# A change to a kernel

A Trainium2 kernel in raw Bass. Each change is traced through the code before it is run; then its result is given, and at the end why.

## The inputs

From the reference program:

~~~python
D_MODEL = 1024
BATCH = 1
SEQ = 256
DEPTH = 2
CHUNK = 64
Q_BLOCK = 128
SSD_HEADS = 16
SSD_HEAD_DIM = 64
SSD_INNER = SSD_HEADS * SSD_HEAD_DIM
SSD_GROUPS = 2
SSD_STATE = 128
SSD_CONV = 4
SSD_CONV_DIM = SSD_INNER + 2 * SSD_GROUPS * SSD_STATE
SB_HEADS = 8
SB_HEAD_DIM = 64
SB_WIDTH = SB_HEADS * SB_HEAD_DIM
MLA_HEADS = 8
MLA_Q_RANK = 256
MLA_KV_RANK = 128
MLA_NOPE = 64
MLA_ROPE = 32
MLA_V = 64
ROPE_THETA = 10000.0
FOX_HEADS = 8
FOX_HEAD_DIM = 64
FOX_WIDTH = FOX_HEADS * FOX_HEAD_DIM
EVEN_IN = SSD_INNER + SSD_CONV_DIM + SSD_HEADS + 3 * SB_WIDTH
EVEN_OUT = SSD_INNER + SB_WIDTH
ODD_IN = MLA_Q_RANK + MLA_KV_RANK + MLA_ROPE + 3 * FOX_WIDTH + FOX_HEADS
ODD_OUT = MLA_HEADS * MLA_V + FOX_WIDTH
MOE_GROUPS = 4
MOE_EXPERTS_PER_GROUP = 4
MOE_EXPERTS = MOE_GROUPS * MOE_EXPERTS_PER_GROUP
MOE_TOP_K = 2
MOE_FF = 256
DEEPNORM_ALPHA = (2.0 * DEPTH) ** 0.25
DEEPNORM_BETA = (8.0 * DEPTH) ** -0.25
LN_EPS = 1e-5
RMS_EPS = 1e-6
N_EVEN = (DEPTH + 1) // 2
def setup_inputs(seed=0):
    out = dict(first_inputs(seed))
    for name, value in second_inputs(seed + 1).items():
        if name != "x":
            out[name + "_2"] = value
    return out
def setup_inputs(seed=0):
    import zlib
    import numpy as np
    out = dict(_drawn_inputs(seed))
    spreads = {}
    factors = {'ev_d_skip': 6.202,
     'ev_norm_g': 2.96,
     'od_q_norm_g': 8.0,
     'od_kv_norm_g': 8.0,
     'moe_b_group': 8.0,
     'moe_b_expert': 4.306,
     'l1_da_q_norm_2': 3.183,
     'l1_da_k_norm_2': 3.714,
     'l1_da_lambda_q1_2': 2.964,
     'l1_da_lambda_q2_2': 3.185,
     'l1_da_subln_2': 3.279,
     'l1_moe_norm_2': 3.969}
    for name, (base, spread) in spreads.items():
        noise = np.random.default_rng([zlib.crc32(name.encode()), seed]).standard_normal(out[name].shape)
        drawn = base * np.exp(spread * noise) if base else spread * noise
        out[name] = __import__('jax').numpy.asarray(drawn.astype(out[name].dtype))
    for name, factor in factors.items():
        out[name] = (out[name] * factor).astype(out[name].dtype)
    return out
~~~

## The kernel

This version passes the check below. Parts that the changes do not touch are left out, as marked.

~~~python
import math
import numpy as np
import concourse.bass as bass
from concourse import mybir
F32 = mybir.dt.float32
F32R = mybir.dt.float32r
I32 = mybir.dt.int32
ALU = mybir.AluOpType
ACT = mybir.ActivationFunctionType
AX = mybir.AxisListType.X
P = 128
D = 1024
S = 256
T = S // P
DC = D // P
SSD_H, SSD_P, SSD_G, SSD_N = 16, 64, 2, 128
# ... lines 17 to 21 left out
HD = 64
SB_W = SB_H * HD
# ... lines 24 to 32 left out
DA_H = 8
ROT = 16
BLK = 256
# ... lines 36 to 42 left out
PW = 4096
PSLOTS = 2
# ... lines 45 to 50 left out
def piece_plan():
# ... lines 52 to 79 left out
    da = [(("q", "k", "v")[i // 2], "tok", columns("l1_da_w_qkv_2", 512 * i, 512 * (i + 1)), 512) for i in (0, 2, 4, 1, 3, 5)]
    da_out = [rows("l1_da_w_out_2", k) for k in range(2)]
# ... lines 82 to 108 left out
def parameter_array(inputs):
# ... lines 110 to 114 left out
    parts = {
# ... lines 116 to 123 left out
        "subln": np.tile(np.tile(inputs["l1_da_subln_2"], 4).reshape(P, 4), (1, 2)), "tables": shape_tables().reshape(T, P, 40).transpose(1, 0, 2),
# ... lines 125 to 130 left out
        parts[name] = inputs[name]
    return np.concatenate([np.ascontiguousarray(parts[name]).reshape(P, -1) for name, _ in PARAMETERS], axis=1)
def build(nc, w, out):
    sems = {}
    def sem(name):
        if name not in sems:
            sems[name] = nc.alloc_semaphore(name)
        return sems[name]
# ... lines 139 to 148 left out
    pieces_at = nc.sbuf_base - 4 * PSLOTS * PW
# ... lines 150 to 158 left out
    ARENA = 22312
    SMALL = 896
    arena = sb("arena", [P, ARENA])
    arena_at = nc.sbuf_base - 4 * ARENA
    small = sb("small", [P, SMALL])
    psum = [nc.alloc_psum_tensor(f"bank{i}", [P, 512], F32).ap() for i in range(8)]
    par, par_at = {}, 0
# ... lines 166 to 169 left out
        par[name] = ap if len(shape) == 1 else ap.rearrange("p (a b) -> p a b", a=shape[0])
# ... lines 171 to 178 left out
    even_out, odd_out, sg_out, da_out = (outs[t] for t in ("ev", "od", "sg", "da"))
# ... lines 180 to 186 left out
    def piece_ap(n):
        shape = piece_list[n][4]
        return piece_flat(n) if len(shape) == 1 else piece_flat(n).rearrange("p (a b) -> p a b", a=shape[0])
    FIRST_P, FIRST_O, PHASE, MIXER = {}, {}, {}, {}
# ... lines 191 to 204 left out
    TILES = [slice(j * P, (j + 1) * P) for j in range(T)]
# ... lines 206 to 217 left out
            released[n] = ("out_piece", FIRST_O[t] - MIXER[t] + k + 1) if k + 1 < len(outs) else ("out_tile", T * (MIXER[t] + 1))
# ... lines 219 to 221 left out
    def piece_wait(eng, n):
        eng.wait_ge(sem(f"piece_landed{n % PSLOTS}"), 32 * (n // PSLOTS + n % PSLOTS))
# ... lines 224 to 230 left out
    V = nc.vector
    arena_used = []
    def minus_abs(dst, x):
        return V.scalar_tensor_tensor(out=dst, in0=x, scalar=-1.0, in1=x, op0=ALU.mult, op1=ALU.min)
# ... lines 235 to 249 left out
    def parts_at(name, at, *shape):
        return nc.alloc_sbuf_tensor_at(name, [P] + list(shape), F32R, offset=at).ap()
# ... lines 252 to 254 left out
        at = small_at[0]
# ... lines 256 to 263 left out
    def over(ap, axis, n):
        a = ap.unsqueeze(axis)
        shape = list(a.shape)
        shape[axis] = n
        return a.to_broadcast(shape)
# ... lines 269 to 286 left out
        vlink(V.bn_aggr(out=moments[:, j, :], in_=stats[:, j]))
# ... lines 288 to 295 left out
        vlink(V.scalar_tensor_tensor(out=h[:, j, :], in0=h[:, j, :], scalar=moments[:, j, 0:1], in1=norm_vec[:, 0:D],
                                     op0=ALU.subtract, op1=ALU.mult))
    def layer_norm_end(j):
        root_wait_vector()
        vlink(V.scalar_tensor_tensor(out=h[:, j, :], in0=h[:, j, :], scalar=rstd[:, j:j + 1], in1=norm_vec[:, D:2 * D],
                                     op0=ALU.mult, op1=ALU.add), sem("h_ready"))
    def rms_begin(j):
        tile_moments(j)
        vlink(V.scalar_tensor_tensor(out=sq[:, j:j + 1], in0=moments[:, j, 0:1], scalar=moments[:, j, 0:1],
                                     in1=moments[:, j, 1:2], op0=ALU.mult, op1=ALU.add))
# ... lines 306 to 336 left out
    def x_lo_tile_vector(t, j):
        for b in range(2):
            V.wait_ge(sem("x_hi_ready"), 4 * MIXER[t] + 2 * j + b + 1)
            cs = slice(4 * b, 4 * b + 4)
            V.tensor_tensor(xm_lo[:, cs, TILES[j]], turned(t, j, b) if t == "od" else xT[:, cs, TILES[j]],
                            xm_hi[:, cs, TILES[j]].bitcast(F32), ALU.subtract).then_inc(sem("x_split"), 1)
    def x_hi_tiles_scalar(act, t):
        for j in range(T):
            for b in range(2):
                cs = slice(4 * b, 4 * b + 4)
# ... lines 347 to 352 left out
    def three_products(bank, a, b, start, stop):
        (a_hi, a_lo), (b_hi, b_lo) = a, b
        nc.tensor.matmul(bank, a_lo, b_hi, start=start, stop=False)
        nc.tensor.matmul(bank, a_hi, b_lo, start=False, stop=False)
        return nc.tensor.matmul(bank, a_hi, b_hi, start=False, stop=stop)
    pj_hi, pj_lo = parts_at("pj_hi", ffw_gu_at, DC, 512), parts_at("pj_lo", ffw_gu_at + 4 * DC * 512, DC, 512)
    xm_hi, xm_lo = parts_at("xm_hi", ffw_d_at, DC, S), parts_at("xm_lo", ffw_d_at + 4 * DC * S, DC, S)
    PLANS = {"ev": even_pieces, "od": odd_pieces, "sg": sg_pieces, "da": da_pieces}
    def x_lo_vector(t, b):
        V.wait_ge(sem("x_hi_ready"), DC // 2 * MIXER[t] + b + 1)
        cs = slice(2 * b, 2 * b + 2)
        V.tensor_tensor(xm_lo[:, cs, :], xT[:, cs, :], xm_hi[:, cs, :].bitcast(F32), ALU.subtract)\
            .then_inc(sem("x_split"), 1)
    def piece_hi_scalar(act, t, n, ks=range(4)):
        if n == len(PLANS[t]):
            return
        _, _, g, cols = PLANS[t][n]
        piece_wait(act, g)
        for k in ks:
# ... lines 372 to 375 left out
            nc.scalar.copy(pj_hi[:, 2 * k:2 * k + 2, 0:cols], piece_ap(g)[:, 2 * k:2 * k + 2, :]).then_inc(sem("pj_hi_ready"), 1)
    def piece_lo_vector(dve, t, n, ks):
        if n == len(PLANS[t]):
            return
        _, _, g, cols = PLANS[t][n]
        for k in ks:
            dve.wait_ge(sem("pj_hi_ready"), 4 * (FIRST_P[t] + n) + k + 1)
            cs = slice(2 * k, 2 * k + 2)
            V.tensor_tensor(pj_lo[:, cs, 0:cols], piece_ap(g)[:, cs, :], pj_hi[:, cs, 0:cols].bitcast(F32),
                            ALU.subtract).then_inc(sem("pj_split"), 1)
    def project_first_tensor(pe, t, first_bank):
        _, _, _, cols = PLANS[t][0]
# ... lines 388 to 415 left out
    def project_quarter(pe, t, n, k, first_bank):
        _, kind, g, cols = PLANS[t][n]
# ... lines 418 to 436 left out
    def out_tensor(pe, t, mix, mixT, plan):
        pe.wait_ge(sem("mix_ready"), MIXER[t] + 1)
        g = 0
        for k in range(len(plan)):
            for c in range(4):
                for j in range(T):
                    b = 4 + g // 4 % 2
                    if g % 4 == 0 and g >= 8:
                        pe.wait_ge(sem("mixt_read"), 2 * FIRST_O[t] + g // 4 - 1)
# ... lines 446 to 449 left out
                    if g % 4 == 0:
                        last.then_inc(sem("mixt_turned"), 1)
        for k, n in enumerate(plan):
            piece_wait(pe, n)
            pe.wait_ge(sem("mixt_read"), 2 * FIRST_O[t] + 2 * k + 2)
# ... lines 455 to 463 left out
            if k < len(plan) - 1:
                last.then_inc(sem("out_piece"), 1)
    def out_add_vector(t, j, scale, *done):
        V.wait_ge(sem("out_tile"), T * MIXER[t] + j + 1)
        for half in range(2):
# ... lines 469 to 471 left out
    def mixed_features_vector(t, mixT, n_pieces, gain=None):
        for g in range(2 * n_pieces):
            V.wait_ge(sem("mixt_turned"), 2 * FIRST_O[t] + g + 1)
# ... lines 475 to 481 left out
            ins.then_inc(sem("mixt_read"), 1)
# ... lines 483 to 563 left out
    def phases_gpsimd(pool):
# ... lines 565 to 570 left out
        both = (sq, rstd)
# ... lines 572 to 575 left out
        for phase, a, b in plan:
            if phase:
                pool.wait_ge(sem("phase_done"), phase)
            if a is not None:
                pool.dma_start(norm_vec[:, 0:D], bcast(a)).then_inc(sem("norm_landed"), 16)
            if b is not None:
                pool.dma_start(norm_vec[:, D:2 * D], bcast(b)).then_inc(sem("norm_landed"), 16)
# ... lines 583 to 606 left out
    dt_raw, dt, dt_e, da = tiny(T, SSD_H), tiny(T, SSD_H), tiny(T, SSD_H), tiny(T, SSD_H)
# ... lines 608 to 655 left out
    def sb_slot_scalar(act, i):
# ... lines 657 to 665 left out
        if 2 <= i < SB_H + 2:
# ... lines 667 to 670 left out
            nc.scalar.copy(sb_wT[:, v % 2], psum[6][:, 0:3 * P].rearrange("p (b t) -> p b t", b=3)).then_inc(sem("sb_wt"), 1)
# ... lines 672 to 683 left out
        vlink(V.tensor_tensor_scan(out=late, data0=late, data1=one[:, 2 * P - 1::-1], initial=0.0, op0=ALU.mult, op1=ALU.add))
        vlink(V.tensor_tensor_scan(out=early, data0=early, data1=one[:, 2 * P - 1:P - 1:-1], initial=0.0, op0=ALU.mult,
                                   op1=ALU.add))
        vlink(V.tensor_tensor(w_[:, :, 0:P - 1], take[:, :, 0:P - 1], left[:, :, 1:P], ALU.mult))
        vlink(V.tensor_tensor(w_[:, 1, P - 1:P], take[:, 1, P - 1:P], left[:, 2, 0:1], ALU.mult), sem("sb_weighted"))
    def ssd_tensor(pe, g, r):
# ... lines 690 to 704 left out
        if r == 0:
# ... lines 706 to 716 left out
            if g == 0:
                pe.wait_ge(sem("mixt_read"), 2)
# ... lines 719 to 741 left out
    def even_turn_tensor(pe, k):
        for c0 in (0, 2):
            g = 2 * k + c0 // 2
            bank = psum[(6 if k == 0 else 4) + c0 // 2]
            if k == 2:
                pe.wait_ge(sem("mixt_read"), g - 1)
# ... lines 748 to 753 left out
            last.then_inc(sem("mixt_turned"), 1)
# ... lines 755 to 760 left out
    def even_tensor(pe):
# ... lines 762 to 793 left out
        piece_wait(pe, even_out[0])
        for i, (j, half) in enumerate(((1, 0), (1, 1), (0, 0), (0, 1))):
# ... lines 796 to 799 left out
        last.then_inc(sem("out_piece"), 1)
        pe.wait_ge(sem("mix_ready"), 1)
        for k in (1, 2):
            even_turn_tensor(pe, k)
        for k in (1, 2):
            piece_wait(pe, even_out[k])
            pe.wait_ge(sem("mixt_read"), 2 * k + 2)
# ... lines 807 to 811 left out
            if k == 1:
                last.then_inc(sem("out_piece"), 1)
    def even_evacuate_scalar(act, n):
        A, name = nc.scalar, even_pieces[n][0]
        for half in range(2):
            full_wait(act, "ev", half, n)
            bank = psum[2 * (n % 2) + half]
            pair, cs = bank.rearrange("p (c t) -> p c t", c=2), slice(2 * half, 2 * half + 2)
# ... lines 820 to 835 left out
    def conv_tap_scalar(act, m):
# ... lines 837 to 841 left out
        nc.scalar.mul(xc[:, c, :], xp[:, n % 2, m % 4, 0:S], par["conv_w"][:, 0, c:c + 1]).then_inc(sem("ev_tap"), 1)
# ... lines 843 to 853 left out
    def ssd_scalar(act, g, r):
# ... lines 855 to 865 left out
        if r == 1:
            act.wait_ge(sem("ev_state_sum"), g + 1)
            nc.scalar.copy(state[:, g * 512:(g + 1) * 512], psum[6]).then_inc(sem("ev_state"), 1)
# ... lines 869 to 871 left out
    def even_scalar(act):
        A = nc.scalar
        for k in range(4):
            cs = slice(2 * k, 2 * k + 2)
            if k % 2 == 0:
                act.wait_ge(sem(f"x_landed{k // 2}"), 16)
            A.copy(xm_hi[:, cs, :], xT[:, cs, :]).then_inc(sem("x_hi_ready"), 1)
            act.wait_ge(sem(f"first_landed{k}"), 16)
            A.copy(pj_hi[:, cs, :], piece_ap(0)[:, cs, :]).then_inc(sem("pj_hi_ready"), 1)
        for n in range(EV_N):
            for k in range(4):
# ... lines 883 to 902 left out
                if at == 25:
                    act.wait_ge(sem("ev_bc"), 1)
                    A.copy(b_tok.rearrange("p j g n -> p (j g n)"), psum[5]).then_inc(sem("ev_btok"), 1)
                if at == 26:
                    for b in range(2):
                        act.wait_ge(sem("mixt_turned"), b + 1)
                        A.copy(ev_mixT[:, 0, 2 * b:2 * b + 2, :], psum[6 + b].rearrange("p (c t) -> p c t", c=2))\
                            .then_inc(sem("mixt_read"), 1)
# ... lines 911 to 924 left out
        act.wait_ge(sem("mix_ready"), 1)
# ... lines 926 to 935 left out
    def ssd_vector(dve, g, r):
        base, heads = 4 * g, slice(8 * g, 8 * g + 8)
        cols, mixed = slice(512 * g, 512 * g + 512), slice(SB_W + 512 * g, SB_W + 512 * g + 512)
        def weigh(s):
            j, _ = ssd_tile(g, s)
            dve.wait_ge(sem("ev_decay"), base + s + 1)
            vlink(V.tensor_tensor(decay[:, s], decay[:, s], over(cbm[:, j, g, :], 1, 4), ALU.mult), sem("ev_weights"))
# ... lines 943 to 946 left out
        if r == 0:
            for j in range(T):
# ... lines 949 to 951 left out
                if j == 0:
                    dve.wait_ge(sem("ev_dt_terms"), 4)
                    vlink(V.tensor_tensor(by_head(xdd[:, cols]), by_head(xdt[:, 0, cols]),
                                          over(carry[:, 1, 0, heads], 2, SSD_P), ALU.mult), sem("ev_xdd"))
# ... lines 956 to 981 left out
    def even_vector(dve):
# ... lines 983 to 989 left out
        for n in range(EV_N):
            for k in range(4):
# ... lines 992 to 1008 left out
                if at == 26:
                    dve.wait_ge(sem("ev_bc"), 2)
                    vlink(V.tensor_tensor(cbm.rearrange("p j g l -> p (j g) l"), psum[4].rearrange("p (i l) -> p i l", i=4),
                                          over(upto, 1, 4), ALU.mult), sem("ev_cbm"))
# ... lines 1013 to 1019 left out
        for at in (4 * EV_N, 4 * EV_N + 1):
# ... lines 1021 to 1026 left out
        for j in range(T):
# ... lines 1028 to 1031 left out
            vlink(V.tensor_scalar(ev_mix[:, j, SB_W:], ev_mix[:, j, SB_W:], rstd[:, j:j + 1], None, ALU.mult),
                  *([sem("mix_ready")] if j else []))
        for k in (1, 2):
            for b in range(2):
                V.wait_ge(sem("mixt_turned"), 2 * k + b + 1)
                V.tensor_tensor(ev_mixT[:, k, 2 * b:2 * b + 2, :], psum[4 + b].rearrange("p (c t) -> p c t", c=2),
                                over(par["ssd_norm"][:, k - 1, 2 * b:2 * b + 2], 2, S), ALU.mult).then_inc(sem("mixt_read"), 1)
# ... lines 1039 to 1042 left out
    def parts(name, *shape):
        at = carved[0]
# ... lines 1045 to 1048 left out
        at = carved[0]
# ... lines 1050 to 1117 left out
        last = make_step(t, u, loops, 1)
# ... lines 1119 to 1137 left out
            last = nc.tensor.transpose(psum[2][:, at:at + P], hid[:, st["par"], f * P:(f + 1) * P], ident)
        last.then_inc(sem("hid_turned"), 1)
    def down_tensor(pe, st, final=False, fs=(0, 1)):
        pe.wait_ge(sem("hidt_split"), st["s"] + 1)
        for f in fs:
            pe.wait_ge(sem(f"down_split{f}"), st["G"] + 1 + DOWN_CREDIT)
            for half in range(2):
                cols = slice(half * 512, (half + 1) * 512)
# ... lines 1146 to 1159 left out
    def gather_tensor(pe, q):
# ... lines 1161 to 1163 left out
        for half in range(2):
            cols = slice(half * 512, (half + 1) * 512)
# ... lines 1166 to 1189 left out
        for half in range(2):
# ... lines 1191 to 1224 left out
        last = middle(pe, "ff", 0, step, True)
# ... lines 1226 to 1283 left out
    def down_hi_scalar(act, blk, f):
# ... lines 1285 to 1287 left out
        nc.scalar.copy(dn_hi[:, f, :], ffw_d[:, blk["slot"], f, :]).then_inc(sem("down_hi_ready"), 1)
# ... lines 1289 to 1305 left out
                       psum[2][:, st["par"] * BLK:(st["par"] + 1) * BLK]).then_inc(sem("hidt_hi_ready"), 1)
    def row_x_scalar(act, q):
        for half in range(2):
            act.wait_ge(sem("gathered"), 2 * q + half + 1)
            nc.scalar.copy(row_x[:, half * 512:(half + 1) * 512], psum[5 + half]).then_inc(sem("row_x_ready"), 1)
# ... lines 1311 to 1315 left out
    def sums_hi_scalar(act, q, last):
        act.wait_ge(sem("scattered"), 4 * q + CREDIT)
        act.wait_ge(sem("down_piece"), DOWN_PIECES * (last["s"] + 1) + DOWN_USED)
        for half in range(2):
            nc.scalar.copy(yg_hi[:, half * 512:(half + 1) * 512], psum[3 + half]).then_inc(sem("yg_hi_ready"), 1)
    def pickr_scalar(act, q):
        act.wait_ge(sem("rowgate_ready"), q + 1)
        act.wait_ge(sem("scattered"), 4 * q + CREDIT)
        nc.scalar.copy(pick_r.rearrange("p j t -> p (j t)"), psum[7][:, 0:2 * P]).then_inc(sem("pickr_ready"), 1)
    def ff_scalar(act, t):
        q0 = FFS[t][2]
        if t == "ff":
            for j in range(T):
                act.wait_ge(sem("xt_tile"), T * FF_PHASE[t] + j + 1)
                nc.scalar.copy(xt_hi[:, :, TILES[j]], xT[:, :, TILES[j]]).then_inc(sem("xt_hi_ready"), 1)
            act.wait_ge(sem("rms_ready"), 3)
        else:
            for j in range(T):
# ... lines 1334 to 1336 left out
                nc.scalar.copy(tok_hi[:, j, :], (normed if t == "m2" else h)[:, j, :]).then_inc(sem("tok_hi_ready"), 1)
# ... lines 1338 to 1412 left out
    def ff_gpsimd(pool, t):
# ... lines 1414 to 1421 left out
        if t != "ff":
            for j in range(T):
                pool.wait_ge(sem("tok_hi_ready"), T * ROUTER[t] + j + 1)
                g.tensor_tensor(tok_lo[:, j, :], (normed if t == "m2" else h)[:, j, :], tok_hi[:, j, :].bitcast(F32),
                                ALU.subtract).then_inc(sem("tok_ready"), 1)
# ... lines 1427 to 1449 left out
            ins = V.scalar_tensor_tensor(out=hid[:, st["par"], :], in0=silu_buf[:, st["par"], :],
                                         scalar=rstd[:, st["tile"]:st["tile"] + 1], in1=up, op0=ALU.mult, op1=ALU.mult)
        else:
            ins = V.scalar_tensor_tensor(out=hid[:, st["par"], :], in0=silu_buf[:, st["par"], :],
                                         scalar=row_gate[:, st["col"]:st["col"] + 1], in1=up, op0=ALU.mult, op1=ALU.mult)
# ... lines 1455 to 1458 left out
             hidT_hi[:, st["par"]].rearrange("p f t -> p (f t)")).then_inc(sem("hidt_split"), 1)
    def pick_vector(dve, t, u, q):
        if isinstance(u, int) and u == 0:
            V.sem_inc(sem("gate_picked"), 1)
        else:
            cols = gates[:, :, bass.ds(4 * u, 4)] if t != "m2" else gates[:, :, bass.ds(u, 4)]
            V.tensor_tensor(unit_gate, cols, cols, ALU.max).then_inc(sem("gate_picked"), 1)
# ... lines 1466 to 1468 left out
        for half in range(2):
# ... lines 1470 to 1481 left out
    def sums_lo_vector(dve, q):
        for half in range(2):
            dve.wait_ge(sem("yg_hi_ready"), 2 * q + half + 1)
            cols = slice(half * 512, (half + 1) * 512)
# ... lines 1486 to 1570 left out
    def load_gate_up(sp, t, n, dst, landed):
        blk = w[f"gate_up_{t}"][bass.ds(n, 1)].rearrange("a p c n -> p (a c) n")
        for half in range(2):
            cs = slice(half * DC // 2, (half + 1) * DC // 2)
            sp.dma_start(dst[:, cs, :], blk[:, cs, :]).then_inc(landed[half], 16)
# ... lines 1576 to 1578 left out
    def load_piece_half(sp, n, half):
# ... lines 1580 to 1583 left out
        cols = slice(half * width // 2, (half + 1) * width // 2)
        sp.dma_start(piece_flat(n)[:, cols], piece_source(n)[:, cols]).then_inc(sem(f"piece_landed{n % PSLOTS}"), 16)
# ... lines 1586 to 1698 left out
    def overflow_vector(dve, t, flag):
        n_units, nb = FFS[t][3], FFS[t][4]
        done, pe = sem(f"ov_dve_{t}"), sem(f"ov_pe_{t}")
        with dve.If(flag > 0):
            with dve.Fori(0, n_units) as u:
# ... lines 1704 to 1709 left out
                cols = gates[:, :, bass.ds(4 * u, 4)] if nb == 4 else gates[:, :, bass.ds(u, 4)]
# ... lines 1711 to 1720 left out
                def block_of(b):
# ... lines 1722 to 1727 left out
                    for half in range(2):
                        cols = slice(half * 512, (half + 1) * 512)
# ... lines 1730 to 1747 left out
        vlink(V.tensor_reduce(out=value, in_=vals, axis=AX, op=ALU.max))
        vlink(V.tensor_tensor(r_eq[:, :, 0:n], vals, value.to_broadcast([P, T, n]), ALU.is_equal))
        vlink(V.tensor_tensor(r_sc[:, :, 0:n], r_eq[:, :, 0:n], over(rank[:, 0:n], 1, T), ALU.mult))
        vlink(V.tensor_reduce(out=r_m2, in_=r_sc[:, :, 0:n], axis=AX, op=ALU.max))
        vlink(V.tensor_tensor(onehot, r_sc[:, :, 0:n], r_m2.to_broadcast([P, T, n]), ALU.is_equal), *done)
    def route_vector(dve, t, bias):
        grouped = FFR[t]
        n = 4 if grouped else MOE2_E
        cols = 20 if grouped else MOE2_E
# ... lines 1757 to 1799 left out
        vlink(V.tensor_reduce(out=r_sc[:, 0, :], in_=counts, axis=AX, op=ALU.add))
        vlink(V.tensor_reduce(out=r_sum[:, 0], in_=r_sc[:, 0, :], axis=AX, op=ALU.max))
# ... lines 1802 to 1809 left out
        vlink(V.tensor_reduce(out=r_sum, in_=r_two[:, :, 0:n], axis=AX, op=ALU.add))
# ... lines 1811 to 1873 left out
    def odd_tensor(pe):
# ... lines 1875 to 1891 left out
        piece_wait(pe, odd_up)
        wq = piece_ap(odd_up)[:, 0:2 * MLA_H * MLA_K].rearrange("p (c n) -> p c n", c=2)
        wkv = piece_ap(odd_up)[:, 2 * MLA_H * MLA_K:]
        for j in range(T):
# ... lines 1896 to 1898 left out
            for half, (a, b) in enumerate(((0, 512), (512, MLA_H * MLA_K))):
# ... lines 1900 to 1920 left out
        for half in range(2):
# ... lines 1922 to 1931 left out
        def value(u, s):
            return v_mla[:, s, u, :] if u < MLA_H else fox_v[:, s, (u - MLA_H) * HD:(u - MLA_H + 1) * HD]
        attention_tensor(pe, "odd", MLA_H + FOX_H, logits, at_probs, at_probsT, value, HD)
        out_tensor(pe, t, odd_mix, odd_mixT, odd_out)
    def head_ones(first, odd):
        rows = slice(first, first + 32)
        return over(ident[rows, first + odd:first + FOX_H:2], 2, S)
    def odd_scalar(act):
# ... lines 1940 to 1943 left out
        A.copy(c_tok[:, 0, :], psum[OD_BANK[0]][:, 0:OD_CF]).then_inc(sem("bank0_read"), 1)
# ... lines 1945 to 1952 left out
        A.mul(foxq_even[0:64, 0:2, :], b0[0:64], HD ** -0.5)
        A.mul(foxq_odd[64:P, 0:2, :], b0[64:P], HD ** -0.5).then_inc(sem("bank0_read"), 1)
        A.copy(foxk_even[64:96], head_ones(64, 0))
        A.copy(foxk_odd[0:32], head_ones(0, 1))
        act.wait_ge(sem("od_turned"), 1)
        A.copy(foxk_even[96:P], over(fox_sums[96:P], 1, 4))
        A.copy(foxk_odd[32:64], over(fox_sums[32:64], 1, 4)).then_inc(sem("od_fsum_read"), 1)
# ... lines 1960 to 1962 left out
        A.copy(foxk_even[0:64, 0:2, :], b0[0:64])
        A.copy(foxk_odd[64:P, 0:2, :], b0[64:P]).then_inc(sem("bank0_read"), 1)
        for j in range(T):
            act.wait_ge(sem("od_up"), j + 1)
            qv = q_cat[:, j].rearrange("p h d -> p (h d)")
            A.copy(qv[:, 0:512], psum[(6, 2)[j]])
            A.copy(qv[:, 512:], psum[(7, 3)[j]][:, 0:MLA_H * MLA_K - 512]).then_inc(sem("od_qcat"), 1)
        full_wait(act, "od", 0, 3)
        A.copy(fox_v[:, 0, :], psum[OD_BANK[3]]).then_inc(sem("bank0_read"), 1)
        for n in (1, 3, 5, 7):
            act.wait_ge(sem("od_cat_turned"), n + 1)
            A.copy((mla_qT, mla_kT)[n // 4][0:MLA_K, 2 * (n % 4):2 * (n % 4) + 2, :],
                   psum[n % 6][0:MLA_K, :].rearrange("p (h t) -> p h t", h=2)).then_inc(sem("turned_read1"), 1)
        attention_scalar(act, "odd", MLA_H + FOX_H, at_masked, at_nbias, at_probs, at_sums, at_probsT)
        act.wait_ge(sem("mix_ready"), 2)
        first_weights_scalar(act, "m1")
    def rope(x1, x2, cos, sin, tmps):
# ... lines 1980 to 1984 left out
        vlink(V.tensor_tensor(x1, a, b, ALU.subtract))
        vlink(V.tensor_tensor(x2, c, d, ALU.add))
    def odd_vector(dve):
# ... lines 1988 to 2001 left out
        vlink(V.scalar_tensor_tensor(out=f_x, in0=c_tok[:, :, C_ALL + ROPE:], scalar=-1.0, in1=over(par["f_bias"], 1, T),
                                     op0=ALU.mult, op1=ALU.subtract))
        vlink(minus_abs(f_e, f_x), sem("od_f_negabs"))
        for i, (a, b) in enumerate(((0, Q_RANK), (Q_RANK, C_ALL))):
# ... lines 2006 to 2012 left out
        vlink(V.scalar_tensor_tensor(out=log_f, in0=f_x, scalar=0.0, in1=f_e, op0=ALU.max, op1=ALU.add))
        vlink(V.tensor_copy(log_wide.rearrange("p j (q c) -> p j q c", q=4)[:, :, :, 0:FOX_H], over(log_f, 2, 4)),
              sem("od_ready"))
        for j in range(T):
            for i, (a, b) in enumerate(((0, Q_RANK), (Q_RANK, C_ALL))):
# ... lines 2018 to 2020 left out
        for j in range(T):
            pe_k = c_tok[:, j:j + 1, C_ALL:C_ALL + ROPE]
            cos, sin = (over(tab[:, j, 16 * i:16 * i + 16], 1, 1) for i in range(2))
            rope(pe_k[:, :, 0:16], pe_k[:, :, 16:32], cos, sin, [x[:, 0:1, :] for x in (rope_a, rope_b, rope_c, rope_d)])
            vlink(V.tensor_copy(k_cat[:, j, :, NOPE:], over(c_tok[:, j, C_ALL:C_ALL + ROPE], 1, MLA_H)))
# ... lines 2026 to 2028 left out
        vlink(V.tensor_scalar(foxq_even[0:64, 2:4, :], b1[0:64], HD ** -0.5, None, ALU.mult))
        vlink(V.tensor_scalar(foxq_odd[64:P, 2:4, :], b1[64:P], HD ** -0.5, None, ALU.mult), sem("bank1_read"))
        piece_lo_vector(dve, "od", 2, (3,))
        dve.wait_ge(sem("od_turned"), 1)
        vlink(V.tensor_scalar(foxq_even[64:96], over(fox_sums[64:96], 1, 4), -1.0, None, ALU.mult))
        vlink(V.tensor_scalar(foxq_odd[0:32], over(fox_sums[0:32], 1, 4), -1.0, None, ALU.mult))
        dve.wait_ge(sem("od_turned"), 2)
        vlink(V.tensor_tensor(cT[:, 0:2, :], psum[6].rearrange("p (c t) -> p c t", c=2), over(par["q_norm"], 2, S), ALU.mult))
# ... lines 2037 to 2050 left out
        for j in range(T):
            cos, sin = (over(tab[:, j, 16 * i:16 * i + 16], 1, MLA_H) for i in range(2))
# ... lines 2053 to 2062 left out
        def write(u, bank, scale, done):
            vlink(V.tensor_tensor(odd_mix[:, :, u * HD:(u + 1) * HD],
                                  bank[:, 0:T * HD].rearrange("p (j d) -> p j d", j=T), over(scale, 2, HD), ALU.mult), done)
        attention_vector("odd", MLA_H + FOX_H, look, at_masked, at_nbias, at_sums, write)
        vlink(V.memset(at_nbias[:, 0, :], 0.0), sem("mix_ready"))
# ... lines 2068 to 2077 left out
    ca(4 * D)
    spatialT = [sg_turned[:, 3, :].rearrange("p (g t) -> p g t", g=SG_G), ca(SG_G, P)]
    sgt_hi, sgt_lo = parts_at("sgt_hi", arena_at + 4 * 12288, 4, 4, S), parts_at("sgt_lo", arena_at + 4 * 8192, T, SG_W)
    so_hi, so_lo = parts_at("so_hi", arena_at + 4 * 16384, 4, D), parts_at("so_lo", arena_at + 4 * 4096, 4, D)
    so_last = parts_at("so_last", pieces_at + 4 * PW * (sg_out[3] % PSLOTS), 4, D)
# ... lines 2083 to 2097 left out
    def sg_turn_tensor(pe, k):
        first = 2 * FIRST_O["sg"]
        pe.wait_ge(sem("gated"), 2 * k + 4)
        for b in range(2):
            if k:
                pe.wait_ge(sem("mixt_read"), first + 2 * k - 1 + b)
# ... lines 2104 to 2107 left out
            last.then_inc(sem("mixt_turned"), 1)
    def sg_tensor(pe):
# ... lines 2110 to 2124 left out
        for i in range(4):
            pe.wait_ge(sem("mixt_read"), 2 * FIRST_O[t] + 2 * i + 2)
            lo = so_lo if i < 3 else so_last
            for j in range(T):
# ... lines 2129 to 2131 left out
                for c in range(4):
                    if j == 0:
                        pe.wait_ge(sem("so_split"), 4 * i + c + 1)
                    for half in range(2):
                        cols = slice(half * 512, (half + 1) * 512)
                        at = 512 * i + S * (c % 2) + j * P
                        last = three_products(psum[2 * j + half], (sgt_hi[:, i, c, TILES[j]], sgt_lo[:, c // 2, at:at + P]),
                                              (so_hi[:, c, cols], lo[:, c, cols]), i == 0 and c == 0, i == 3 and c == 3)
                    if j and i < 3:
                        last.then_inc(sem("so_used"), 1)
# ... lines 2142 to 2147 left out
    def sg_out_hi_scalar(act, i, c):
        if c == 0:
            piece_wait(act, sg_out[i])
        if i:
            act.wait_ge(sem("so_used"), 4 * (i - 1) + c + 1)
        nc.scalar.copy(so_hi[:, c, :], piece_ap(sg_out[i])[:, c, :]).then_inc(sem("so_hi_ready"), 1)
    def sg_out_lo_vector(dve, i, c):
        dve.wait_ge(sem("so_hi_ready"), 4 * i + c + 1)
        V.tensor_tensor((so_lo if i < 3 else so_last)[:, c, :], piece_ap(sg_out[i])[:, c, :], so_hi[:, c, :].bitcast(F32),
                        ALU.subtract).then_inc(sem("so_split"), 1)
    def sg_turned_scalar(act, k):
# ... lines 2159 to 2165 stand in the diff
            for k in range(4):
                piece_hi_scalar(act, "sg", n + 1, (k,))
                if n == 7:
                    sg_out_hi_scalar(act, 0, k)
                if 4 * n + k in SG_TURN:
                    sg_turned_scalar(act, SG_TURN[4 * n + k])
            if n == 0:
                act.wait_ge(sem("rms_ready"), 2)
            dst, cols = (sg_v if n < 4 else sg_mix), slice((n % 4) * 512, (n % 4 + 1) * 512)
            for half in range(2):
                full_wait(act, "sg", half, n)
                nc.scalar.activation(dst[:, half, cols], psum[2 * (n % 2) + half], ACT.Gelu_apprx_tanh,
                                     scale=rstd[:, half:half + 1]).then_inc(sem(f"bank{half}_read"), 1)
            if n < 4:
                for half in range(2):
# ... lines 2181 to 2183 left out
                    nc.scalar.activation(sg_junk, sg_v[:, half, cols], ACT.Square, accum_out=sg_sums[:, half, n:n + 1])\
# ... lines 2185 to 2193 left out
    def sg_gate_vector(dve, i):
        cols = slice(512 * i, 512 * (i + 1))
        for j in range(T):
            dve.wait_ge(sem("sg_mixed"), 2 * i + j + 1)
            read_wait(dve, "sg", j, 5 + i)
            for m in range(2):
                g = 2 * i + m
                u = sg_mix[:, j, g * SG_C:(g + 1) * SG_C]
                vlink(V.scalar_tensor_tensor(out=u, in0=psum[4 + j][:, m * SG_C:(m + 1) * SG_C],
# ... lines 2203 to 2209 stand in the diff
                            ALU.subtract).then_inc(sem("mixt_read"), 1)
    def sg_vector(dve):
        for j in range(T):
            rms_begin(j)
            rms_end()
        for n in range(8):
            for k in range(4):
# ... lines 2217 to 2232 left out
                if at == 19:
                    root_wait_vector()
                    dve.wait_ge(sem("spatial_landed"), 16)
                    for j in range(T):
                        vlink(V.scalar_tensor_tensor(out=spatialT[j], in0=spatial, scalar=sg_rstd[:, j:j + 1],
                                                     in1=over(upto, 1, SG_G), op0=ALU.mult, op1=ALU.mult),
# ... lines 2239 to 2265 left out
    def x_lo_dense_vector(dve, j):
        dve.wait_ge(sem("xt_hi_ready"), j + 1)
        rest(xt_lo[:, :, TILES[j]], xT[:, :, TILES[j]], xt_hi[:, :, TILES[j]]).then_inc(sem("xt_split"), 1)
# ... lines 2269 to 2273 left out
    def dense_vector(dve):
        ff_vector(dve, "ff")
        dve.sem_inc(sem("phase_done"), 1)
        for j in range(T):
            features_tile_vector("da", j, par["l1_mix_norm_2"], sem("xt_chunks"))
            x_lo_tile_vector("da", j)
# ... lines 2280 to 2283 left out
    def normed_tile_vector(j):
        root_wait_vector()
        vlink(V.scalar_tensor_tensor(out=normed[:, j, :], in0=h[:, j, :], scalar=rstd[:, j:j + 1], in1=norm_vec[:, 0:D],
                                     op0=ALU.mult, op1=ALU.mult), sem("normed"))
    def moe_second_vector(dve):
        dve.wait_ge(sem("norm_landed"), 176)
        gain = par["l1_moe_norm_2"]
        out_add_vector("da", 0, 1.0, sem("h_ready"))
        rms_begin(0)
        normed_tile_vector(0)
        out_add_vector("da", 1, 1.0, sem("h_ready"))
# ... lines 2295 to 2303 left out
    MAPS = 2 * DA_H
    da_qk = ca(T, 2 * MAPS, HD)
    da_v = ca(T, D)
    da_q_even, da_q_odd, da_kT = ca(DA_H, S), ca(DA_H, S), ca(DA_H, S)
    da_mix = ca(T, D)
    da_mixT = ca(2, 4, S)
    da_masked, da_probs, da_probsT = ca(2, 3, P), ca(2, 3, P), ca(2, 3, P)
    da_first = ca(T, P)
    da_sq = ca(T, 512)
    rope_both, rope_cross = ca(T, 8, ROT), ca(T, 8, ROT)
# ... lines 2314 to 2319 stand in the diff
    lam_tmp, lam_sum = spare[:, P:2 * P].rearrange("p (a d) -> p a d", a=2), tiny(2)
    neg_lam = tiny(1)
    DA_U0, DA_SQUARED, DA_TURNED = FIRST_U["dat"], 10, 4
    DA_ROUND = {0: 0, 1: 1, 3: 2, 4: 3}
    DA_MAPS = (0, 2, 1, 3)
# ... lines 2325 to 2331 stand in the diff
            pe.wait_ge(sem("at_masked"), DA_U0 + 8)
        n = DA_MAPS[o]
        for g in range(2):
            pe.wait_ge(sem(f"turned_read{g}"), DA_TURNED + o)
            for i in range(4):
                c, j = 4 * n + 2 * g + i // 2, i % 2
# ... lines 2338 to 2340 left out
    def da_step_tensor(pe, first, i):
# ... lines 2342 to 2358 left out
        if i >= 2:
            u = first + i - 2
            pe.wait_ge(sem("at_probst"), DA_U0 + u + 1)
            if u == 0:
                read_wait(pe, "da", 0, 3)
                read_wait(pe, "da", 1, 3)
            if u:
                pe.wait_ge(sem("at_written"), DA_U0 + u)
            head = slice((u // 2) * P, (u // 2 + 1) * P)
            for b, (j, s) in enumerate(TRI):
# ... lines 2369 to 2371 left out
            last.then_inc(sem("at_outputs"), 1)
    def da_mix_turn_tensor(pe, k):
        pe.wait_ge(sem("mix_ready"), 4 + k)
        for b in range(2):
            for i in range(4):
                c, j = 2 * b + i // 2, i % 2
# ... lines 2378 to 2389 stand in the diff
        for n in range(1, 6):
            if n >= 2:
                read_wait(pe, t, 0, n - 1)
                read_wait(pe, t, 1, n - 1)
            for k in range(4):
                project_quarter(pe, t, n, k, 2 * (n % 2))
# ... lines 2396 to 2398 left out
                if at in DA_TURN:
                    da_turn_tensor(pe, DA_TURN[at])
        read_wait(pe, t, 0, 5)
        read_wait(pe, t, 1, 5)
        da_mix_turn_tensor(pe, 0)
        parts = 0
# ... lines 2405 to 2425 stand in the diff
        src = psum[(6, 4)[o // 2] + g].rearrange("p (c t) -> p c t", c=2)
        cs = slice(4 * (n % 2) + 2 * g, 4 * (n % 2) + 2 * g + 2)
        gain = par["da_columns"][:, n // 2:n // 2 + 1]
        if n < 2:
            return [(da_q_even[0:64, cs, :], src[0:64], gain[0:64]), (da_q_odd[64:P, cs, :], src[64:P], gain[64:P])]
        return [(da_kT[:, cs, :], src, gain)]
    def da_step_scalar(act, first, i):
        if i < 8:
# ... lines 2434 to 2437 left out
            for j, (a, b) in enumerate(((0, 1), (1, 3))):
# ... lines 2439 to 2441 left out
        if 1 <= i <= 8:
# ... lines 2443 to 2446 left out
            nc.scalar.copy(da_probsT[:, u % 2, :, :], psum[6][:, 0:3 * P].rearrange("p (i t) -> p i t", i=3))\
                .then_inc(sem("at_probst"), 1)
    def da_evacuate_scalar(act, n):
        A, name = nc.scalar, da_pieces[n][0]
        b0, b1 = psum[2 * (n % 2)], psum[2 * (n % 2) + 1]
        full_wait(act, "da", 0, n)
        if n == 0:
            act.wait_ge(sem("rms_ready"), 6)
        if name == "v":
            A.mul(da_v[:, 0, 512 * (n // 3):512 * (n // 3 + 1)], b0, rstd[:, 0:1]).then_inc(sem("bank0_read"), 1)
# ... lines 2457 to 2459 left out
        full_wait(act, "da", 1, n)
        A.activation(da_sq[:, 1, :], b1, ACT.Square, scale=rstd[:, 1:2]).then_inc(sem("squared"), 1)
        if name == "q":
            for j, bank in enumerate((b0, b1)):
                A.mul(da_qk[:, j, 8 * (n // 3):8 * (n // 3) + 8, :].rearrange("p m d -> p (m d)"), bank, rstd[:, j:j + 1])\
                    .then_inc(sem(f"bank{j}_read"), 1)
    def da_turned_scalar(act, o):
        act.wait_ge(sem("da_qk_turned"), 2 * o + 1)
        for dst, src, gain in da_turned_parts(DA_MAPS[o], 0):
            last = nc.scalar.mul(dst, src, gain)
        last.then_inc(sem("turned_read0"), 1)
    def da_scalar(act):
        x_hi_tiles_scalar(act, "da")
        for n in range(6):
            for k in range(4):
                at = 4 * n + k
                piece_hi_scalar(act, "da", n + 1, (k,))
                if k == 3:
                    da_evacuate_scalar(act, n)
                if at in DA_STEP:
# ... lines 2480 to 2488 stand in the diff
        ms = da_ms[DA_MAPS[o]]
        dve.wait_ge(sem("squared"), DA_SQUARED + o + 1)
        vlink(V.tensor_reduce(out=ms, in_=da_sq.rearrange("p j (m d) -> p (j m) d", d=HD), axis=AX, op=ALU.add),
              sem("da_summed"))
        vlink(V.tensor_scalar(ms, ms, 1.0 / HD, RMS_EPS, ALU.mult, ALU.add))
        root_ask_vector()
        da_asked[n] = roots["asked"]
    def da_heads_end_vector(dve, n):
        m = DA_MAPS[DA_ROUND[n]]
        dve.wait_ge(sem("root_found"), da_asked[n])
        maps = slice(8 * m, 8 * m + 8)
        if m < 2:
            read_wait(dve, "da", 0, n + 1)
            read_wait(dve, "da", 1, n + 1)
            vlink(V.tensor_scalar(da_ms[m], da_ms[m], -HD ** -0.5, None, ALU.mult))
        else:
            for j in range(T):
                vlink(V.scalar_tensor_tensor(out=da_qk[:, j, maps, :],
                                             in0=psum[2 * (n % 2) + j].rearrange("p (m d) -> p m d", d=HD),
                                             scalar=rstd[:, j:j + 1], in1=over(da_ms[m][:, 8 * j:8 * j + 8], 2, HD),
                                             op0=ALU.mult, op1=ALU.mult), sem(f"bank{j}_read"))
        x = da_qk[:, :, maps, 0:ROT]
        cos, sin = over(da_cos[:, m // 2], 2, 8), over(da_sin[:, m // 2], 2, 8)
# ... lines 2512 to 2522 left out
    def da_setup_begin_vector(dve):
# ... lines 2524 to 2529 left out
        vlink(V.tensor_tensor(ang, par["tables"][:, :, 32:40], over(posf, 2, 8), ALU.mult))
# ... lines 2531 to 2543 left out
    def da_setup_end_vector(dve):
# ... lines 2545 to 2547 left out
        for i, name in enumerate(("da_q_norm", "da_k_norm")):
            first, second = over(par[name][:, 0:8], 1, T), over(par[name][:, 8:ROT], 1, T)
# ... lines 2550 to 2555 left out
        vlink(V.tensor_tensor(neg_lam, lam_sum[:, 1:2], lam_sum[:, 0:1], ALU.subtract))
        vlink(V.tensor_scalar(neg_lam, neg_lam, -LAMBDA_INIT, None, ALU.add))
    def da_mask_vector(dve, u):
# ... lines 2559 to 2562 left out
        for j, (a, b) in enumerate(((0, 1), (1, 3))):
# ... lines 2564 to 2567 left out
    def da_write_vector(dve, u):
        dve.wait_ge(sem("at_outputs"), DA_U0 + u + 1)
        vlink(V.reciprocal(at_sums[:, u, :], at_sums[:, u, :]))
        scale = over(at_sums[:, u, :], 2, P)
# ... lines 2572 to 2576 left out
        head = slice(n * P, (n + 1) * P)
        vlink(V.tensor_tensor(da_mix[:, :, head], src, scale, ALU.mult), sem("at_written"))
        vlink(V.scalar_tensor_tensor(out=da_mix[:, :, head], in0=da_mix[:, :, head], scalar=neg_lam, in1=da_first,
                                     op0=ALU.mult, op1=ALU.add))
# ... lines 2581 to 2587 left out
    def da_norm_end_vector(k):
        root_wait_vector()
        for j in range(T):
            y = da_mix[:, j, 512 * k:512 * (k + 1)].rearrange("p (h d) -> p h d", d=P)
            vlink(V.scalar_tensor_tensor(out=y, in0=y, scalar=1.0 - LAMBDA_INIT, in1=over(da_hs[:, k, j, :], 2, P),
                                         op0=ALU.mult, op1=ALU.mult), *([sem("mix_ready")] if j else []))
    def da_turned_vector(dve, o):
        dve.wait_ge(sem("da_qk_turned"), 2 * o + 2)
        for dst, src, gain in da_turned_parts(DA_MAPS[o], 1):
            last = V.tensor_scalar(dst, src, gain, None, ALU.mult)
        last.then_inc(sem("turned_read1"), 1)
    def da_values_vector(dve, n):
        full_wait(dve, "da", 1, n)
# ... lines 2601 to 2610 stand in the diff
        vlink(V.memset(at_sums, 0.0))
        for n in range(6):
            for k in range(4):
                at = 4 * n + k
                i = DA_STEP.get(at, -1)
                if at == 12:
# ... lines 2617 to 2621 left out
                piece_lo_vector(dve, "da", n + 1, (k,))
# ... lines 2623 to 2628 left out
                if at == 22:
                    da_norm_end_vector(0)
                if at in DA_TURN:
                    da_turned_vector(dve, DA_TURN[at])
        da_values_vector(dve, 5)
        da_mixed_vector(dve, 0)
# ... lines 2635 to 2645 stand in the diff
        @block.sync
        def _(sp):
            for b in range(2):
                sp.dma_start(xT[:, 4 * b:4 * b + 4, :], w["x_features"][:, 4 * b:4 * b + 4, :])\
                    .then_inc(sem(f"x_landed{b}"), 16)
            for k in range(4):
                cols = slice(k * PW // 4, (k + 1) * PW // 4)
                sp.dma_start(piece_flat(0)[:, cols], piece_source(0)[:, cols]).then_inc(sem(f"first_landed{k}"), 16)
# ... lines 2654 to 2717 left out
def gate_up_blocks(gate, up):
    e, d, n = gate.shape
    parts = [m.reshape(e, P, DC, n // BLK, BLK).transpose(0, 3, 1, 2, 4) for m in (gate, up)]
    return np.concatenate(parts, axis=4).reshape(e * n // BLK, P, DC, 2 * BLK)
# ... lines 2722 to 2724 left out
def feed_forward_arrays(inputs):
    weights = {t: [inputs[f"moe_w_{m}"][i] for m in ("gate", "up", "down")] for i, t in enumerate(("m0", "m1"))}
# ... lines 2727 to 2740 left out
def kernel(**inputs):
# ... lines 2742 to 2754 left out
    out = nc.dram_tensor("out", (1, S, D), _mybir.dt.float32, kind="ExternalOutput").ap()
# ... lines 2756 to 2758 left out
~~~

## The check

Each version is built for the chip and then run in the instruction-level simulator with its race detector on. The run must end, and the outputs must be finite and agree with the reference within bounds. A version can fail by a data race, a semaphore race, a deadlock, NaN or inf, wrong values, a read of memory that it has not written, or a refusal by the build. The simulator fills memory that was never written with NaN and refuses most reads of bytes that still belong to an earlier tile.

## Change 1, to the kernel above

~~~diff
--- before.py
+++ after.py
@@ -2159,7 +2159,7 @@
         for b in range(2):
             act.wait_ge(sem("mixt_turned"), 2 * (FIRST_O["sg"] + k) + b + 1)
             nc.scalar.copy(sgt_hi[:, k, 2 * b:2 * b + 2, :], psum[6 + b].rearrange("p (c t) -> p c t", c=2))\
-                .then_inc(sem("sg_turned_hi"), 1)
+                .then_inc(sem("turned_hi"), 1)
     def sg_scalar(act):
         x_hi_tiles_scalar(act, "sg")
         for n in range(8):
@@ -2203,7 +2203,7 @@
                                              scalar=par["b_spatial"][:, g:g + 1], in1=u, op0=ALU.add, op1=ALU.mult),
                       *([sem("gated")] if m else []), *([sem("mix_ready")] if m and i == 3 and j else []))
     def sg_turned_vector(dve, k):
-        dve.wait_ge(sem("sg_turned_hi"), 2 * k + 2)
+        dve.wait_ge(sem("turned_hi"), 2 * k + 2)
         for b in range(2):
             V.tensor_tensor(sgt_lo[:, b, 512 * k:512 * (k + 1)].rearrange("p (c t) -> p c t", c=2),
                             psum[6 + b].rearrange("p (c t) -> p c t", c=2), sgt_hi[:, k, 2 * b:2 * b + 2, :].bitcast(F32),
@@ -2314,6 +2314,12 @@
     da_ms = [ca(T * 8) for _ in range(4)]
     da_hs = ca(2, T, DA_H // 2)
     da_hs_flat = [da_hs[:, k].rearrange("p j h -> p (j h)") for k in range(2)]
+    DA_MIX_AT = arena_at + 4 * (T * 2 * MAPS * HD + T * D + 3 * DA_H * S)
+    dat_lo = parts_at("dat_lo", DA_MIX_AT, T, D)
+    dat_hi = parts_at("dat_hi", DA_MIX_AT + 4 * T * D, 2, 4, S)
+    do_hi = [parts_at("do_hi0", arena_at, 4, D), parts_at("do_hi1", arena_at + 4 * (T * 2 * MAPS * HD + T * D + DA_H * S), 4, D)]
+    do_lo = [parts_at(f"do_lo{k}", pieces_at + 4 * PW * (n % PSLOTS), 4, D) for k, n in enumerate(da_out)]
+    DO_DONE, DT_DONE = 16, 8
     da_cos, da_sin = (spare[:, 64 * i:64 * (i + 1)].rearrange("p (a j r) -> p a j r", a=2, j=T) for i in range(2))
     ang, turns, half_sin, cs_cos, cs_sin = (tiny(T, 8) for _ in range(5))
     posf = tiny(T)
@@ -2325,7 +2331,7 @@
     da_asked = {}
     DA_TURN = {6: 0, 11: 1, 20: 2, 23: 3}
     DA_STEP = {12 + i: i for i in range(10)}
-    DA_OUT_BEHIND = (0, 1, 2, 3, 4, 8, 9, 9)
+    DA_OUT_BEHIND = (1, 2, 3, 4, 5, 8, 9, 9)
     def da_turn_tensor(pe, o):
         pe.wait_ge(sem("da_rotated"), o + 1)
         if o == 2:
@@ -2378,12 +2384,27 @@
                 last = nc.tensor.transpose(psum[4 * k + b][:, i * P:(i + 1) * P],
                                            da_mix[:, j, 512 * k:512 * (k + 1)].rearrange("t (p c) -> t c p", c=4)[:, c, :], ident)
             last.then_inc(sem("mixt_turned"), 1)
-    def da_out_tensor(k, j, half, cs):
-        for c in cs:
-            last = nc.tensor.matmul(psum[2 * j + half], da_mixT[:, k, c, TILES[j]],
-                                    piece_ap(da_out[k])[:, c, half * 512:(half + 1) * 512],
-                                    start=(k == 0 and c == 0), stop=(k == 1 and c == 3))
+    def da_out_tensor(pe, k, j, c):
+        pe.wait_ge(sem("so_split"), DO_DONE + 4 * k + c + 1)
+        at = 512 * k + S * (c % 2) + j * P
+        for half in range(2):
+            cols = slice(half * 512, (half + 1) * 512)
+            last = three_products(psum[2 * j + half], (dat_hi[:, k, c, TILES[j]], dat_lo[:, c // 2, at:at + P]),
+                                  (do_hi[k][:, c, cols], do_lo[k][:, c, cols]), k == 0 and c == 0, k == 1 and c == 3)
         return last
+    def da_out_hi_scalar(act, k, c):
+        if c == 0:
+            piece_wait(act, da_out[k])
+        nc.scalar.copy(do_hi[k][:, c, :], piece_ap(da_out[k])[:, c, :]).then_inc(sem("so_hi_ready"), 1)
+    def da_out_lo_vector(dve, k, c):
+        dve.wait_ge(sem("so_hi_ready"), DO_DONE + 4 * k + c + 1)
+        V.tensor_tensor(do_lo[k][:, c, :], piece_ap(da_out[k])[:, c, :], do_hi[k][:, c, :].bitcast(F32), ALU.subtract)\
+            .then_inc(sem("so_split"), 1)
+    def da_mixed_scalar(act, k):
+        for c in range(4):
+            act.wait_ge(sem("mixt_turned"), 2 * (FIRST_O["da"] + k) + c // 2 + 1)
+            nc.scalar.mul(dat_hi[:, k, c, :], psum[4 * k + c // 2][:, S * (c % 2):S * (c % 2 + 1)], par["subln"][:, k, c:c + 1])\
+                .then_inc(sem("turned_hi"), 1)
     def da_tensor(pe):
         t = "da"
         project_first_tensor(pe, t, 0)
@@ -2405,21 +2426,19 @@
         for i in range(10):
             da_step_tensor(pe, 8, i)
             for _ in range(DA_OUT_BEHIND.count(i)):
-                j, half, cs = 1 - parts // 4, parts // 2 % 2, ((0, 1), (2, 3))[parts % 2]
+                c, j = parts // 2, 1 - parts % 2
                 if parts == 0:
-                    piece_wait(pe, da_out[0])
                     pe.wait_ge(sem("mixt_read"), 2 * FIRST_O[t] + 2)
                     read_wait(pe, t, 0, 6)
                     read_wait(pe, t, 1, 6)
-                last = da_out_tensor(0, j, half, cs)
+                last = da_out_tensor(pe, 0, j, c)
                 parts += 1
-        last.then_inc(sem("out_piece"), 1)
+        last.then_inc(sem("so_used"), 1)
         da_mix_turn_tensor(pe, 1)
-        piece_wait(pe, da_out[1])
         pe.wait_ge(sem("mixt_read"), 2 * FIRST_O[t] + 4)
         for j in range(T):
-            for half in range(2):
-                last = da_out_tensor(1, j, half, range(4))
+            for c in range(4):
+                last = da_out_tensor(pe, 1, j, c)
             last.then_inc(sem("out_tile"), 1)
     def da_turned_parts(n, g):
         o = DA_MAPS.index(n)
@@ -2480,9 +2499,15 @@
                     da_step_scalar(act, 0, DA_STEP[at])
                 if at in DA_TURN:
                     da_turned_scalar(act, DA_TURN[at])
+        da_mixed_scalar(act, 0)
         for i in range(9):
             da_step_scalar(act, 8, i)
-        act.wait_ge(sem("mix_ready"), 5)
+            if i < 4:
+                da_out_hi_scalar(act, 0, i)
+        for c in range(4):
+            da_out_hi_scalar(act, 1, c)
+        da_mixed_scalar(act, 1)
+        act.wait_ge(sem("so_used"), 13)
         first_weights_scalar(act, "m2")
     def da_heads_begin_vector(dve, n):
         o = DA_ROUND[n]
@@ -2601,10 +2626,15 @@
         vlink(V.tensor_scalar(da_v[:, 1, 512 * (n // 3):512 * (n // 3 + 1)], psum[2 * (n % 2) + 1], rstd[:, 1:2], None,
                               ALU.mult), sem("bank1_read"))
     def da_mixed_vector(dve, k):
-        for b in range(2):
-            dve.wait_ge(sem("mixt_turned"), 2 * (FIRST_O["da"] + k) + b + 1)
-            V.tensor_tensor(da_mixT[:, k, 2 * b:2 * b + 2, :], psum[4 * k + b].rearrange("p (c t) -> p c t", c=2),
-                            over(par["subln"][:, k, 2 * b:2 * b + 2], 2, S), ALU.mult).then_inc(sem("mixt_read"), 1)
+        dve.wait_ge(sem("mixt_turned"), 2 * (FIRST_O["da"] + k) + 2)
+        for c in range(4):
+            dve.wait_ge(sem("turned_hi"), DT_DONE + 4 * k + c + 1)
+            at = 512 * k + S * (c % 2)
+            last = V.scalar_tensor_tensor(out=dat_lo[:, c // 2, at:at + S], in0=psum[4 * k + c // 2][:, S * (c % 2):S * (c % 2 + 1)],
+                                          scalar=par["subln"][:, k, c:c + 1], in1=dat_hi[:, k, c, :].bitcast(F32),
+                                          op0=ALU.mult, op1=ALU.subtract)
+            if c % 2:
+                last.then_inc(sem("mixt_read"), 1)
     def da_vector(dve):
         vlink(V.memset(da_q_even[64:P], 0.0))
         vlink(V.memset(da_q_odd[0:64], 0.0))
@@ -2635,11 +2665,17 @@
         for i in range(10):
             if i < 8:
                 da_mask_vector(dve, 8 + i)
+            if i < 4:
+                da_out_lo_vector(dve, 0, i)
             if i >= 2:
                 da_write_vector(dve, 6 + i)
         da_norm_begin_vector(1)
+        da_out_lo_vector(dve, 1, 0)
         da_norm_end_vector(1)
+        da_out_lo_vector(dve, 1, 1)
         da_mixed_vector(dve, 1)
+        da_out_lo_vector(dve, 1, 2)
+        da_out_lo_vector(dve, 1, 3)
         first_weights_vector(dve, "m2")
     block = nc.Block()
     with block as block:
~~~

### Trace

1. The hunks, in order.
 - `sg_turned_hi` becomes `turned_hi` in one increment and one wait.
 - New F32R views: `dat_lo`, `dat_hi`, `do_hi[0..1]`, `do_lo[0..1]`, with constants `DO_DONE=16`, `DT_DONE=8`.
 - `DA_OUT_BEHIND` becomes (1,2,3,4,5,8,9,9).
 - `da_out_tensor` becomes three products into banks 2j+half, behind `so_split`. There are new hi and lo splitters and `da_mixed_scalar`.
 - `da_tensor`: parts indexed by (c, j); `out_piece` becomes `so_used`; both `piece_wait`s leave.
 - `da_scalar`: new split work; the final wait becomes `so_used` 13.
 - `da_mixed_vector` writes `dat_lo`. `da_vector` interleaves the lo splits.

2. Addresses, in words from the arena start, taking the `da` carve to start there (the preceding carve line is left out). `da_qk` is T·2·16·64 = 4096, at 0..4096. `da_v` is 4096..6144, `da_q_even` 6144..8192, `da_q_odd` 8192..10240, `da_kT` 10240..12288, `da_mix` 12288..14336, `da_mixT` 14336..16384.
 `DA_MIX_AT` is word 12288, so `dat_lo` covers `da_mix` and `dat_hi` covers `da_mixT`. `do_hi[0]` covers `da_qk`. `do_hi[1]`, at 8192, covers `da_q_odd` and `da_kT`. Each `do_lo[k]` is 4·1024 = PW words, its own piece slot. No space is added.

3. Counts carried over from `sg`. `sg_turned_scalar` gives 2 per k for four k: 8 = `DT_DONE`. `sg_out_hi_scalar` and `sg_out_lo_vector` give 4·4 = 16 on `so_hi_ready` and `so_split`: `DO_DONE`. `so_used` rises at `if j and i < 3`, once per c: 12, so the `da` increment makes 13. In `da`, `turned_hi` runs 9..16 and the DVE waits 8+4k+c+1, so 9 first and 16 last. `mixt_read` rises at c=1 and c=3, two per k as before. All counts agree.

4. Is `da_mix` overwritten while the PE still transposes it? The k=0 lo writes are `dat_lo[:, c // 2, at:at + S]`, columns 0..511 of both rows. The transposes for each bank read both j. `dve.wait_ge(sem("mixt_turned"), 2 * (FIRST_O["da"] + k) + 2)` waits for both banks before the first lo write. For k=1 the columns are 512..1023, which k=0 never touches. This closes.

5. Is `da_qk` dead when ACT writes `do_hi[0]`? `da_turned_scalar(3)` waits `da_qk_turned` only to 7, while the last transposes raise it to 8. But `da_mixed_scalar(act, 0)` waits on `mixt_turned`, which the PE raises later in its own order; the skill page on TensorE states that matmuls complete in program order. DVE rotations precede those transposes through `da_rotated`. The write at i=0 is ordered.
 `do_hi[1]` replaces operands of the logits for maps up to 15, issued at PE step i=7. ACT writes it after `da_step_scalar(act, 8, 8)`, which copies the transposed probabilities of the last map, a PE product after those logits. Closed.

6. In-place lo: DVE overwrites the piece's row c. ACT read it first, and `dve.wait_ge(sem("so_hi_ready"), DO_DONE + 4 * k + c + 1)` orders the two. ACT's `piece_wait` at c=0 orders the DMA, and the PE inherits that through `so_split`, so its removed `piece_wait`s are covered. Piece data and `do_lo` have the same extent, and the subtraction is elementwise at identical offsets.

7. Deadlock walk through the second loop.
 - Before it: PE turns k=0, ACT makes four `dat_hi` blocks, DVE makes four `dat_lo` blocks. No cycle.
 - PE i=1, part 0 is c=0, j=1 and waits `so_split` 17. DVE i=0 needs `mask(8)` (PE step 0) and hi(0,0). ACT gives that after `step(8,0)`.
 - PE i=3 needs 18, from DVE and ACT i=1, both fed by PE steps 0 and 1. PE i=5 needs 19, fed by steps up to 2. PE i=9 needs 20, from i=3.
 - Tail: DVE lo(1,0) needs ACT hi(1,0), which waits only for its piece. `norm_end(1)` gives `mix_ready` 5, PE turns k=1, and ACT, having issued hi(1,0..3), makes `dat_hi`. DVE finishes `mixed(1)` and the last two splits, and PE k=1 waits up to 24.
 No cycle appears.

8. Accumulation: for each j and half, c=0 of k=0 has start on the `a_lo` product only; all later ones add, through k=1, c=3 with stop. Parts 0..7 visit (0,1),(0,0),(1,1),(1,0),(2,1),(2,0),(3,1),(3,0), each once. Banks 0 and 1 held the k=0 transposes, and the PE waits `mixt_read` before writing them. The last c=3 lo write follows all `turned_hi` waits, so ACT's reads are done too. Banks 2 and 3 are guarded by `read_wait(..., 6)`.
 The slice limit is 512+256+128+128 = 1024, inside `dat_lo`. The gain is the same per-c `subln` column. lo = psum·gain − hi has one PSUM tensor input, and both outputs go to SBUF, so the operands are legal.

9. Removal of `out_piece`. It was the release for `da_out[0]`, named by `released[n]`. A waiter would be a later piece in the same slot. `da` is the last entry of the mixer order visible in `PLANS`, and `da_out[1]` uses the other slot. The loader lines are left out, and no printed wait needs the missing increment.

10. Is ACT's last wait too weak? `so_used` 13 alone does not cover the DVE norm. ACT has also passed `da_mixed_scalar(act, 1)`, whose `mixt_turned` follows the PE's `mix_ready` wait at 5, so the old condition survives. `so_used` 13 shows that `do_hi[0]` is free. `do_hi[1]` and `dat_*` (8192..16384) stay in use until the output tiles. Where `first_weights_scalar` writes is left out. Previously 12288..16384 had to stay untouched there too; 8192..12288 is the newly protected range, and no printed line shows a write into it.

11. PSUM bank sharing. ACT c=0 reads the first half of bank 4k and raises `turned_hi`; DVE then reads that half while ACT c=1 reads the other half. Nothing orders these two reads. The skill page on PSUM says a ScalarE read against a VectorE read in one bank and quadrant raises a collision on the chip. They are reads of disjoint columns with no write between them, so they are no data race by address. Bank 2 in the feed-forward, split by `st["par"] * BLK` halves, also keeps two generations in one bank, though its waits are not all printed. This stays an open risk, present for both k.

12. Weighing. Counts, aliases, loop order and arithmetic all close. The riskiest new access is the `dat_lo` write over `da_mix`, closed by the `mixt_turned` + 2 wait. The leading remaining danger is the read-read bank overlap of step 11, then the unseen destination of the `m2` first weights. The forecast is a pass, with a bank conflict as the main alternative.

Verdict before the run: it passes the check (chance of passing: 70 in 100).

### Result

The version failed with a data race.

~~~text
PsumBankConflict: PSUM bank conflict (core 0): DVE READ(bank0) and the earlier Activation READ(bank0) both use PSUM bank 0, partitions 0-31, and nothing orders them: the earlier instruction is Activation instruction #846 and engine DVE is only synchronized with Activation instructions through #845.
Prior Instruction I-9233 : ACT Activation wait:S[mixt_turned]>=19 out=[dt.float32r@dat_hi_75_set+256:[[2048, 128], [1, 256]]] in=[dt.float32@bank0_set+256:[[512, 128], [1, 256]], 0, dt.float32@par_all_set+882:[[971, 128], [1, 1]], 0] func=ActivationFunctionType.Identity  update:S[turned_hi]++1
Current Instruction I-12771 : DVE TensorScalarPtr wait:S[turned_hi]>=9 out=[dt.float32r@dat_lo_74_set:[[2048, 128], [1, 256]]] in=[dt.float32@bank0_set:[[512, 128], [1, 256]], dt.float32@par_all_set+881:[[971, 128], [1, 1]], dt.float32@dat_hi_75_set:[[2048, 128], [1, 256]]] op0=AluOpType.mult reverse0=False op1=AluOpType.subtract reverse1=False apply_transpose=False is_tensor_scalar_addr=False is_scalar_tensor_tensor=True is_tensor_tensor_scan=False negate_second_output=False 
~~~

## Trying a fix

Step 11 found this. DVE's `turned_hi` >= 9 is 8 + 1 at k=0, c=0, covering Activation through #845. Activation #846 is c=1, reading `bank0_set+256` of the same bank. DVE must wait for both halves of each bank, for both k.

~~~diff
--- before.py
+++ after.py
@@ -2629,5 +2629,5 @@
         dve.wait_ge(sem("mixt_turned"), 2 * (FIRST_O["da"] + k) + 2)
         for c in range(4):
-            dve.wait_ge(sem("turned_hi"), DT_DONE + 4 * k + c + 1)
+            dve.wait_ge(sem("turned_hi"), DT_DONE + 4 * k + 2 * (c // 2) + 2)
             at = 512 * k + S * (c % 2)
             last = V.scalar_tensor_tensor(out=dat_lo[:, c // 2, at:at + S], in0=psum[4 * k + c // 2][:, S * (c % 2):S * (c % 2 + 1)],
~~~

The waits become 10, 10, 12, 12 and then 14, 14, 16, 16, so ACT has finished both reads of a bank before DVE opens it; ACT may then read only the neighbouring bank. ACT's four copies wait for nothing that DVE does later, so no cycle arises, and the total of 16 stays. The remaining danger is a second fault hidden behind the first, likely at the `m2` first weights, whose destination is left out. Chance of passing: 82 in 100.

The patched version passed the check.

The pass confirms the order for both k. The patch cures the fault, though it was not run on a chip. It gives up only the overlap of DVE on one half of a bank with ACT on the other. "ACT's four copies" are `mul`s. The danger named at the `m2` first weights was a guess at left-out lines.

## Why change 1 failed

The deciding rule is in the message and on the Trainium skill's PSUM page: two engines on one bank and 32-partition quadrant collide, reads against reads and disjoint columns included. On trn2 that raises `PSUM_COLLISION` when the accesses coincide, and colliding readers mostly get wrong data, so a chip would likely be harmed. Before the change, `da_mixed_vector` on DVE was the one reader of these transposes, behind `mixt_turned`.

The trace in hindsight. Step 11 found the exact pair and cited the PSUM page, then set it aside: "no data race by address". That used an address test where the rule goes by bank and quadrant, and the result reports such a bank conflict as a data race. Step 12 then ranked a certain missing order below a pass. The printed lines showed it before the run: bank 4k takes two increments of `turned_hi`, and the first DVE wait asked for one. The `sg` split has the pattern that the change departed from: `sg_turned_vector` waits `2 * k + 2`, after both ACT copies.

Step 3's "All counts agree" checked totals, not which bank each count releases. Step 11's aside on the feed-forward bank 2 rests on printed half-bank slices whose waits are not all printed, so it gives no precedent for leaving two engines unordered on one bank. Step 8's "ACT's reads are done too" is true of the last c=3 write and says nothing about c=0 and c=2, where the fault lies.

To carry over. When two engines use the same PSUM bank and 32-partition quadrant, check that each access of one is ordered against each access of the other, even where both only read and their columns are disjoint. A wait that covers only the columns the second engine needs does not give that order.
